# A change to a kernel

A Trainium2 kernel in raw Bass. Each change is traced through the code before it is run; then its result is given, and at the end why.

## The inputs

From the reference program:

~~~python
D_MODEL = 2048
BATCH = 1
SEQ = 256
DEPTH = 1
N_META = 16
CONV_W = D_MODEL // 2
N_CONV_GROUPS = 16
CONV_K = 3
RWKV_W = D_MODEL // 2
HEAD_N = 64
N_RWKV_HEADS = RWKV_W // HEAD_N
DECAY_LORA = 96
AAA_LORA = 96
GATE_LORA = 256
D_FF = 5632
FFN_K = 3
RMS_EPS = 1e-6
GN_EPS = 64e-5
DECAY_SCALE = math.exp(-0.5)
CONV_COLS = 3 * CONV_W
RWKV_COLS = 3 * RWKV_W + DECAY_LORA + AAA_LORA + GATE_LORA
IN_COLS = CONV_COLS + RWKV_COLS
N_MIXERS = 4
HEAD_DIM = 64
N_HEADS = D_MODEL // HEAD_DIM
N_KV_HEADS = N_HEADS // 4
GQA_GROUP = N_HEADS // N_KV_HEADS
WINDOW = 128
Q_BLOCK = 128
DIFF_HEADS = D_MODEL // (2 * HEAD_DIM)
DIFF_V_DIM = 2 * HEAD_DIM
HGRN_HEAD_DIM = 128
HGRN_HEADS = D_MODEL // HGRN_HEAD_DIM
HGRN_CHUNK = 64
IDX_HEADS = 16
IDX_DIM = 64
TOPK_MAX = 256
CONV_WIDTH = 3
NUM_BUCKETS = 32
MAX_DISTANCE = 128
N_SWA = len(range(0, DEPTH, N_MIXERS))
N_DIFF = len(range(1, DEPTH, N_MIXERS))
N_HGRN = len(range(2, DEPTH, N_MIXERS))
SWA_IN = sum(SWA_SPLITS)
def setup_inputs(seed=0):
    out = dict(first_inputs(seed))
    for name, value in second_inputs(seed + 1).items():
        if name != "x":
            out[name + "_2"] = value
    return out
def setup_inputs(seed=0):
    import zlib
    import numpy as np
    out = dict(_drawn_inputs(seed))
    spreads = {}
    factors = {'w_decay_up': 8.0, 'k_k': 7.489, 'ln_x_b': 3.223, 'swa_sinks_2': 5.346}
    for name, (base, spread) in spreads.items():
        noise = np.random.default_rng([zlib.crc32(name.encode()), seed]).standard_normal(out[name].shape)
        drawn = base * np.exp(spread * noise) if base else spread * noise
        out[name] = __import__('jax').numpy.asarray(drawn.astype(out[name].dtype))
    for name, factor in factors.items():
        out[name] = (out[name] * factor).astype(out[name].dtype)
    return out
~~~

## The kernel

This version passes the check below. Parts that the changes do not touch are left out, as marked.

~~~python
import math
from contextlib import ExitStack
import numpy as np
import concourse.bass as bass
from concourse import mybir
F32 = mybir.dt.float32
F32R = mybir.dt.float32r
ALU = mybir.AluOpType
ACT = mybir.ActivationFunctionType
P = 128
D = 2048
KT = D // P
SEQ = 256
N_META = 16
L = SEQ + N_META
# ... lines 16 to 21 left out
N_HEADS = 32
# ... lines 23 to 26 left out
MASKED = -1e30
# ... lines 28 to 30 left out
PROJECTIONS = [("w_in", 13, 8), ("w_out", 4, 8), ("gate_up", 22, 8), ("down", 4, 22),
               ("in2", 6, 8), ("out2", 4, 8), ("up2", 22, 8), ("down2", 4, 22)]
FIRST, GROUPS, CHUNKS = {}, {}, {}
_n = 0
for _name, _g, _c in PROJECTIONS:
    FIRST[_name], GROUPS[_name], CHUNKS[_name] = _n, _g, _c
    _n += _g * _c
N_CHUNKS = _n
RING = 4
# ... lines 40 to 42 left out
for _name, _w in [("g_pre_mix", KT), ("g_post_mix", KT), ("g_pre_ffn", KT), ("g_post_ffn", KT),
                  ("norm0", KT), ("norm1", KT), ("norm2", KT), ("norm3", KT), ("mu", 28), ("w0", RT),
# ... lines 45 to 64 left out
FIRST_FILL = 7 * 8
# ... lines 66 to 78 left out
WEAVE_FIRST = FIRST["in2"] + 24
# ... lines 80 to 88 left out
WOVEN_OUT = (_n - 48) // 2
# ... lines 90 to 100 left out
def program(nc, d):
    with ExitStack() as ctx:
        def sem(name):
            return ctx.enter_context(nc.semaphore(name))
# ... lines 105 to 115 left out
        raw = persistent("raw", [P, RING, 2, 512])
        wh = persistent("wh", [P, RING, 2, 512], F32R)
        wl = persistent("wl", [P, RING, 2, 512], F32R)
# ... lines 119 to 135 left out
        h = region("h", [P, KT, L], 0)
        xh = region("xh", [P, KT, L], 17408, F32R)
        xl = region("xl", [P, KT, L], 34816, F32R)
        x2 = region("x2", [P, KT, 2, SEQ], 17408, F32R)
# ... lines 140 to 161 left out
        table = region("table", [32, N_HEADS], 82816)
        onehot = region("onehot", [32, 384], 160448)
        maskrow = region("maskrow", [32, 384], 161984)
        erow = region("erow", [32, 384], 163520)
# ... lines 166 to 190 left out
        mix = region("mix", [P, KT, LG], 116000)
# ... lines 192 to 198 left out
        mixf = region("mixf", [P, KT, SEQ], 52224)
        qf = region("qf", [P, KT, SEQ], 52224)
# ... lines 201 to 204 left out
        yy = region("yy", [P, KT, 2, SEQ], 113664, F32R)
# ... lines 206 to 209 left out
        pt = region("pt", [P, 2, 6, QB], 158784)
        _o = [LENT + 16 * L]
        small = []
        for name, shape in (("sinks", [P, N_HEADS]), ("nsinks", [P, N_HEADS]), ("negmax", [P, 2, 2, 2]),
                            ("rowsum", [P, 2, 2, 2]), ("rdenom", [P, 2, 2, 2])):
            small.append(at(name, shape, F32, _o[0]))
            _o[0] += 4 * int(np.prod(shape[1:]))
        sinks, nsinks, negmax, rowsum, rdenom = small
        mix2 = region("mix2", [P, KT, SEQ], 52224)
        ps = ctx.enter_context(nc.psum_tensor("ps", [P, 8, 512], F32))
        landed = [sem(f"landed{i}") for i in range(RING)]
        high_ready, low_ready, chunk_used = sem("high_ready"), sem("low_ready"), sem("chunk_used")
# ... lines 222 to 227 stand in the diff
        x_high, x_low, h_ready = sem("x_high"), sem("x_low"), sem("h_ready")
        sq_ready, sq_added = sem("sq_ready"), sem("sq_added")
        last_sq, scaled_ready, eps_ready = sem("last_sq"), sem("scaled_ready"), sem("eps_ready")
        tile_done = sem("tile_done")
        ss_done, root_ready, rstd_ready = sem("ss_done"), sem("root_ready"), sem("rstd_ready")
        group_read = sem("group_read")
        cv_ready, sg_ready, av_ready, act_high, act_low = (sem("cv_ready"), sem("sg_ready"), sem("av_ready"),
                                                           sem("act_high"), sem("act_low"))
        dve_step, z_edge_zero = sem("dve_step"), sem("z_edge_zero")
        yv_ready, y_high, y_low = sem("yv_ready"), sem("y_high"), sem("y_low")
        z_ready = sem("z_ready")
# ... lines 239 to 272 left out
        SUMS = [("w_in", L), ("w_out", LG), ("gate_up", LG), ("down", SEQ),
                ("in2", SEQ), ("out2", SEQ), ("up2", SEQ), ("down2", SEQ)]
        SUM = {name: s for s, (name, _) in enumerate(SUMS)}
# ... lines 276 to 278 left out
        SQUARES = {name: KT - 4 if name in OUTPUTS else KT for name in SUM}
        SQ0 = {name: sum(SQUARES[x] for x, _ in SUMS[:s]) for name, s in SUM.items()}
# ... lines 281 to 288 left out
        XSPLIT = {"w_in": 0, "gate_up": 1, "in2": 2, "up2": 3}
# ... lines 290 to 307 left out
        HEAD_ROWS = [slice(0, HEAD), slice(HEAD, P)]
        block = ctx.enter_context(nc.Block())
        @block.sync
        def _(sp):
            def tiles_in(j):
                sp.dma_start(h[:, 2 * j:2 * j + 2, :], d["ht"][:, 2 * j:2 * j + 2, :]).then_inc(h_landed[j], 16)
            constants = [(ones, "ones", consts), (table, "table", consts), (onehot, "onehot", consts),
                         (maskrow, "maskrow", consts), (ident, "ident", consts), (bones, "bones", consts),
                         (aup, "aup", lora_landed), (wdu, "wdu", lora_landed), (reset, "reset", lora_landed),
                         (lmask, "lmask", lora_landed), (gmask, "gmask", lora_landed), (identc, "identc", lora_landed),
                         (center, "center", lora_landed)]
            for name, groups, chunks in PROJECTIONS:
                weights = d[name]
                first = FIRST[name]
                if first == 0:
                    for j in range(RING):
                        if j == 1:
# ... lines 325 to 333 stand in the diff
                        sp.dma_start(raw[:, n % RING], weights[n]).then_inc(landed[n % RING], 16)
                        if n < 2 * RING:
                            tiles_in(n)
                            continue
                        for dst, src, sem_of in later[0:2]:
                            sp.dma_start(dst[:], d[src]).then_inc(sem_of, 16)
                        later = later[2:]
                        if n == 3 * RING - 1:
                            sp.dma_start(vec[:, KT:N_VEC], d["vec"][:, KT:N_VEC]).then_inc(vec_rest, 16)
                start = 4 if first == 0 else 0
                with sp.Fori(start, groups * chunks // RING) as i:
                    for j in range(RING):
                        sp.wait_ge(low_ready, i * RING + (first + j - RING + 1))
                        sp.dma_start(raw[:, j], weights[i * RING + j]).then_inc(landed[j], 16)
            for k in range(0, KT, 4):
                sp.wait_ge(h_ready, 16 * 3 + k + 4)
                sp.dma_start(d["out"][:, k:k + 4, :], h[:, k:k + 4, TU:L]).then_inc(stored, 16)
            sp.wait_ge(stored, 16 * 4)
        @block.gpsimd
        def _(pool):
# ... lines 354 to 360 left out
            for s, (name, n) in enumerate(SUMS):
                q0 = SQ0[name]
# ... lines 363 to 384 left out
                else:
                    with pool.Fori(1, KT // 2 - 2) as i:
# ... lines 387 to 390 left out
                    scale(KT - 1)
                    add(KT - 4, 0)
                    add(KT - 3, 1)
                    add(KT - 2, 0)
                    add(KT - 1, 1)
# ... lines 396 to 405 left out
                if s:
                    continue
# ... lines 408 to 422 left out
            for k in range(1, KT, 2):
                pool.tensor_tensor(mixf[:, k], mixf[:, k], rstd_post[:, 0:SEQ], ALU.mult).then_inc(scaled_ready, 1)
        @block.scalar
        def _(act):
            def high(n, slot):
                if not isinstance(n, int):
                    act.wait_ge(landed[slot], (n - slot) * (16 // RING) + 16)
                    act.wait_ge(chunk_used, n - (RING - 1))
                else:
                    act.wait_ge(landed[slot], 16 * (n // RING + 1))
                    if n >= RING:
                        act.wait_ge(chunk_used, n - RING + 1)
                act.activation(wh[:, slot], raw[:, slot], ACT.Copy).then_inc(high_ready, 1)
            def highs(first, count, slot=0):
                if isinstance(first, int):
                    count = clamp(first, count)
                for c in range(count):
                    high(first + c, (slot + c) % RING)
            def clamp(first, count):
                return max(0, min(count, N_CHUNKS - first))
            def square(src, index, n):
                if index >= 2:
                    act.wait_ge(sq_added, index - 1)
                act.activation(sq[:, index % 2, 0:n], src, ACT.Square).then_inc(sq_ready, 1)
            def take_root(name):
                act.wait_ge(ss_done, SUM[name] + 1)
                for b, col, t, n in sum_parts(name):
                    last = act.activation(root[:, t:t + n], ps[:, b, col:col + n], ACT.Sqrt, scale=1.0 / D, bias=eps[:, 0:1])
                last.then_inc(root_ready, 1)
# ... lines 452 to 469 stand in the diff
                        highs(4 + c - 3, 1, (c - 3) % RING)
                if first:
                    highs(first + 16, 1)
# ... lines 473 to 479 stand in the diff
                    x = OUTPUTS.index(name)
                    for k in range(4):
                        if k < 3:
                            act.wait_ge(tile_done, 3 * x + k + 1)
                        else:
                            act.wait_ge(chunk_used, FIRST[name] + 4 * CHUNKS[name])
                        act.activation(sq_last[:, k, 0:n], ps[:, 4 + k, 0:n], ACT.Square).then_inc(last_sq, 1)
                    highs(kept(name), 1, kept(name) % RING)
                    return
                if name in WIDE:
                    b = 4 * (g % 2)
                    act.wait_ge(chunk_used, FIRST[name] + (g + 1) * CHUNKS[name])
                    act.activation(second[:], ps[:, b:b + 4, SEQ:2 * SEQ], ACT.Copy).then_inc(second_ready, 1)
                act.wait_ge(group_read, G0[name] + g + 1)
                for k in range(4 * g, 4 * g + 4):
                    square(src[:, k, :], SQ0[name] + k, n)
            def kept(name):
                return min(FIRST[name] + 4 * CHUNKS[name] + RING - 1, N_CHUNKS)
            def plain(name, evacuate, skipped=0, stops={}, ahead=0, late=0):
                first, per = FIRST[name], CHUNKS[name]
                for g in range(skipped, GROUPS[name]):
# ... lines 501 to 510 left out
                    highs(start, head, start % RING)
# ... lines 512 to 515 left out
                    else:
                        highs(start + head, count - head, (start + head) % RING)
# ... lines 518 to 520 left out
                evacuate(GROUPS[name] - 1)
            def more(first, count):
                slot = first % RING
                with act.Fori(0, count // RING) as i:
                    highs(i * RING + first, RING, slot)
                highs(first + count // RING * RING, count % RING, slot)
            act.dma_start(h[:, 0:2, :], d["ht"][:, 0:2, :]).then_inc(h_landed[0], 16)
            act.dma_start(vec[:, 0:KT], d["vec"][:, 0:KT]).then_inc(vec_landed, 16)
            act.wait_ge(eps_ready, 2)
            act.activation(warmed[:, 1:2], eps[:], ACT.Sqrt)
            act.wait_ge(vec_landed, 16)
            def first_tile(k):
# ... lines 533 to 541 stand in the diff
            act.activation(z[:, 2:4, 1:L + 1], z[:, 2:4, 1:L + 1], ACT.Sigmoid).then_inc(pre_act, 1)
            def rates(half):
                act.wait_ge(pre_pe, 1 + half)
                for f in range(4 * half, 4 * half + 4):
                    last = act.activation(b_[:, f], ps[:, 4 + f % 4, 0:L], ACT.Sigmoid, bias=vcol("a0", f))
                last.then_inc(pre_act, 1)
            def decay_rates(half):
                act.wait_ge(pre_pe, 3 + half)
                for f in range(4 * half, 4 * half + 4):
                    last = act.activation(sw[:, f], ps[:, f % 4, 0:L], ACT.Sigmoid, bias=vcol("w0", f))
                last.then_inc(pre_act, 1)
            def lengths(half):
                act.wait_ge(pre_pe, 5 + half)
                act.activation(rkr[:, TILE_HALF[half]], ps[:, 4:8, 0:L], ACT.Sqrt).then_inc(pre_act, 1)
            highs(20, 2)
            rates(0)
            highs(22, 3, 2)
            rates(1)
            highs(25, 3, 1)
            highs(28, 2)
            decay_rates(0)
            highs(30, 3, 2)
# ... lines 564 to 566 left out
            highs(33, 3, 1)
            highs(36, 2)
            lengths(0)
            highs(38, 3, 2)
            lengths(1)
            highs(41, 3, 1)
# ... lines 573 to 579 left out
            highs(44, 8)
            act.wait_ge(pre_dve, 3)
            decays(0)
            highs(52, 8)
            def refill(s):
                g = ENDED.get(s - 2)
                if g in (9, 12):
                    half = (g - 9) // 3
                    act.wait_ge(yv_ready, half + 1)
                    act.activation(ych[:, TILE_HALF[half]], bg[:], ACT.Copy).then_inc(y_high, 1)
                for n in USED[s]:
                    high(n + RING, n % RING)
            def squares_of_y(c):
# ... lines 593 to 595 left out
                act.activation(kn[:, :, t0:t0 + n], b[:, :, 0:n], ACT.Copy).then_inc(ysq_ready, 1)
# ... lines 597 to 601 left out
            def gates(half):
                act.wait_ge(pre_pe, 7 + half)
                act.wait_ge(bk_ready, 2 * N_RC)
                act.activation(gate[:, TILE_HALF[half]], ps[:, 0:4, 0:LG], ACT.Copy)
                for f in range(4 * half, 4 * half + 4):
                    last = act.activation(gatew[:, f], ps[:, f % 4, 0:LG], ACT.Copy, scale=vcol("ln_w", f))
                last.then_inc(pre_act, 1)
            for c in range(N_RC):
                n, t0 = CHUNK_LENGTHS[c], T0[c]
                refill(SLOT[c, "gram"])
                if c < LAST:
                    act.wait_ge(k_turned, c + 1)
                    act.activation(kt[:], bank(6), ACT.Copy).then_inc(kt_ready, 1)
                act.wait_ge(vb_turned, c + 1)
                act.activation(vb[:], bank(4), ACT.Copy).then_inc(vb_ready, 1)
                if c < LAST:
                    act.wait_ge(b_turned, c + 1)
                    act.activation(bt[:], bank(5), ACT.Copy).then_inc(bt_ready, 1)
                refill(SLOT[c, "turn"])
                for l in range(1, LEVELS[c]):
                    act.wait_ge(q_done, inner(c, l))
                    act.activation(qb[:], bank(4), ACT.Copy).then_inc(q_ready, 1)
                    if l == 1:
                        act.wait_ge(z_done, c + 1)
                        act.activation(zb[:], bank(7), ACT.Copy).then_inc(zb_ready, 1)
# ... lines 627 to 637 left out
                act.activation(ub[:], bank(7), ACT.Copy).then_inc(u_ready, 1)
                refill(SLOT[c, "update"])
                act.wait_ge(y_done, c + 1)
                act.activation(kn[:, :, t0:t0 + n], bank(4)[:, :, 0:n], ACT.Copy).then_inc(y_ready, 1)
# ... lines 642 to 646 left out
            act.activation(yrh[:, :, 0:TA - TG], yg[:, :, 0:TA - TG], ACT.Copy).then_inc(y_high, 1)
# ... lines 648 to 652 left out
            act.activation(yrh[:, :, TA - TG:LG], yg[:, :, TA - TG:LG], ACT.Copy).then_inc(y_high, 1)
# ... lines 654 to 659 left out
            def feed_forward(name, block2):
                first = FIRST[name]
# ... lines 662 to 667 left out
                def activated(p):
                    act.wait_ge(av_ready, p + P0 + 1)
                    act.activation(acth[:, bass.ds(p * 4, 4), :], av[:], ACT.Copy).then_inc(act_high, 1)
                def low_halves(p, half):
# ... lines 672 to 674 left out
                    act.activation(ups[half][:], ps[:, 4 * half:4 * half + 4, SEQ:2 * SEQ], ACT.Copy).then_inc(ups_ready, 1)
                def pair(p):
                    if block2:
                        highs(p * 16 + (first + 12), 1)
                        low_halves(p, 0)
                        highs(p * 16 + (first + 13), 2, 1)
                        gated(p)
                        highs(p * 16 + (first + 15), 6, 3)
                        low_halves(p, 1)
                        highs(p * 16 + (first + 21), 3, 1)
                    else:
                        highs(p * 16 + (first + 12), 3)
                        gated(p)
                        highs(p * 16 + (first + 15), 9, 3)
                    activated(p)
                    highs(p * 16 + (first + 24), 4)
                highs(first + 19, 1, 3)
                gated(0)
                highs(first + 20, 4)
                activated(0)
                highs(first + 24, 4)
# ... lines 696 to 707 left out
            highs(FIRST["in2"] + 19, 4, 3)
            act.wait_ge(v_turned, 1)
            act.activation(vt[:], ps[:, 4:6, :], ACT.Copy).then_inc(vt_ready, 1)
            highs(FIRST["in2"] + 23, 5, 3)
# ... lines 712 to 723 left out
            def turn_out(i):
# ... lines 725 to 727 left out
                act.activation(pt[:, i % 2].rearrange("p t q -> p (t q)"),
                               ps[:, 6:8, :].rearrange("p b n -> p (b n)")[:, 0:6 * QB], ACT.Copy).then_inc(pt_ready, 1)
            def out_high(i):
                act.wait_ge(o_done, i + 1)
                act.activation(y2h[:, i], ps[:, 7, SEQ:2 * SEQ], ACT.Copy).then_inc(o_high, 1)
# ... lines 733 to 741 left out
                    turn_out(i - 1)
                for n in WEAVE_USED[i][0]:
                    high(n + RING, n % RING)
            for n in WEAVE_USED[-1][1]:
                high(n + RING, n % RING)
            plain("out2", lambda g: mix_group("out2", g, mix2, SEQ), ahead=WOVEN_OUT)
            take_root("out2")
            opening("up2", lambda k: residual_tile("up2", k, TU, "norm2", 32))
            feed_forward("up2", True)
            plain("down2", lambda g: mix_group("down2", g, mixf, SEQ), ahead=8)
            take_root("down2")
# ... lines 753 to 758 stand in the diff
            def lows(first, count, slot=0):
                for c in range(count):
                    low(first + c, (slot + c) % RING)
            def clamp(first, count):
                return max(0, min(count, N_CHUNKS - first))
            def more(first, count):
                slot = first % RING
                with dve.Fori(0, count // RING) as i:
                    lows(i * RING + first, RING, slot)
                lows(first + count // RING * RING, count % RING, slot)
            def inverse_root(name, dst):
# ... lines 770 to 773 left out
            def x_low_tile(name, k, t0, gain):
                n = TOKENS[name]
                dve.wait_ge(x_high, 16 * XSPLIT[name] + k + 1)
                high, low = x_halves(name)
                dve.scalar_tensor_tensor(low[:, k, 0:n], h[:, k, t0:t0 + n], vcol(gain, k), high[:, k, 0:n].bitcast(F32),
                                         ALU.mult, ALU.subtract).then_inc(x_low, 1)
            def opening(name, tile, finish):
                first = FIRST[name]
                for c in range(8):
                    tile(2 * c)
                    tile(2 * c + 1)
                    if c == 7:
                        finish()
                    if first:
                        if c >= 2:
# ... lines 789 to 795 stand in the diff
                        lows(4 + c - 3, 1, (c - 3) % RING)
# ... lines 797 to 803 stand in the diff
                for g in range(skipped, GROUPS[name]):
                    start = first + g * per + RING
                    count = clamp(start, per)
                    if g == 0:
                        start, count = start + ahead, count + late - ahead
                    if g == 1:
                        start, count = start + late, count - late
                    if name in OUTPUTS and g == GROUPS[name] - 1:
                        count = min(count, per - 1)
                    head = min(count, 1)
                    lows(start, head, start % RING)
                    if g and g - 1 not in stops:
# ... lines 816 to 823 left out
                        lows(start + head, count - head, (start + head) % RING)
                    if g in stops:
                        evacuate(g)
                        stops[g]()
                evacuate(GROUPS[name] - 1)
            def group_full(name, g):
                ahead = {("w_out", 0): 4, ("in2", 0): 6}.get((name, g), 0)
                dve.wait_ge(chunk_used, FIRST[name] + (g + 1) * CHUNKS[name] + ahead)
            def banks(g, t, n):
                b = 4 * (g % 2)
                return ps[:, b:b + 4, t:t + n]
            dve.wait_ge(vec_landed, 16)
# ... lines 836 to 848 stand in the diff
                if g == 0:
                    dve.wait_ge(z_edge_zero, 1)
                dve.tensor_tensor(z[:, 4 * g:4 * g + 4, 1:L + 1], ps[:, b:b + 4, 0:L], over(rstd[:, 0:L], 4),
                                  ALU.mult).then_inc(group_read, 1)
            def z_shift(g):
                dve.wait_ge(group_read, g + 1)
                if g:
                    dve.wait_ge(z_ready, g)
                dve.tensor_tensor(zd[:], z[:, 4 * g:4 * g + 4, 0:L], z[:, 4 * g:4 * g + 4, 1:L + 1],
                                  ALU.subtract).then_inc(dve_step, 1)
                dve.wait_ge(dve_step, steps.add())
                for k in range(4 * g, 4 * g + 4):
# ... lines 861 to 897 left out
                                         ALU.mult).then_inc(dve_step, 1)
                dve.wait_ge(dve_step, steps.add())
                dve.scalar_tensor_tensor(b_[:, :, t0:t0 + n], kn[:, :, t0:t0 + n], -1.0, b_[:, :, t0:t0 + n], ALU.mult,
                                         ALU.mult).then_inc(keys_ready, 1)
            def factors(c):
                n, t0 = CHUNK_LENGTHS[c], T0[c]
                dst = fac[c % 2]
                dve.wait_ge(exp_ready, 2 * c + 2)
                dve.wait_ge(keys_ready, c + 1)
                if n < C:
                    dve.memset(dst[:, :, :, n:C], 0.0)
                dve.tensor_copy(pend[:, c], pe1[:, :, n])
                dve.tensor_tensor(dst[:, :, 0, 0:n], kn[:, :, t0:t0 + n], pe1[:, :, 0:n], ALU.mult)
# ... lines 911 to 920 stand in the diff
            lows(21, 7, 1)
            z_read(2)
            lows(28, 1)
            z_shift(2)
            lows(29, 2, 1)
            keys()
            lows(31, 5, 3)
            z_read(3)
            lows(36, 1)
            z_shift(3)
            lows(37, 2, 1)
            keys_by_rate()
# ... lines 933 to 970 left out
            def conv_rest(s):
                for age in range(4):
                    g = ENDED.get(s - 1 - age)
                    if g is None:
                        continue
# ... lines 976 to 1002 left out
                    elif part == 2 and age == 2:
                        dve.wait_ge(yv_ready, half + 1)
                        dve.wait_ge(y_high, half + 1)
                        dve.tensor_tensor(ycl[:, TILE_HALF[half]], bg[:], ych[:, TILE_HALF[half]].bitcast(F32),
                                          ALU.subtract).then_inc(y_low, 1)
# ... lines 1008 to 1132 left out
            dve.tensor_tensor(yrl[:, :, 0:TA - TG], yg[:, :, 0:TA - TG], yrh[:, :, 0:TA - TG].bitcast(F32),
                              ALU.subtract).then_inc(y_low, 1)
# ... lines 1135 to 1144 left out
            dve.tensor_tensor(yrl[:, :, TA - TG:LG], yg[:, :, TA - TG:LG], yrh[:, :, TA - TG:LG].bitcast(F32),
                              ALU.subtract).then_inc(y_low, 1)
            refill(s + 1)
            def mix_out(name, dst, n):
                def evacuate(g):
                    if g == 3:
# ... lines 1151 to 1154 left out
                        kept = FIRST[name] + 4 * CHUNKS[name] + RING - 1
# ... lines 1156 to 1168 left out
            def residual_tile(name, src, n, t0, post_gain, base):
                def tile(k):
                    if k % 2 if name is None else k not in (0, 2):
                        turn = base // 16 * (KT - 2)
# ... lines 1173 to 1183 left out
            def last_low(name, t0, gain, base):
                def finish():
                    dve.wait_ge(h_ready, base + KT)
                    x_low_tile(name, KT - 1, t0, gain)
# ... lines 1188 to 1207 left out
            def feed_forward(name, block2):
                first = FIRST[name]
# ... lines 1210 to 1256 left out
                def split(p):
                    dve.wait_ge(av_ready, p + P0 + 1)
                    dve.wait_ge(act_high, p + P0 + 1)
                    dve.tensor_tensor(actl[:, bass.ds(p * 4, 4), :], av[:], acth[:, bass.ds(p * 4, 4), :].bitcast(F32),
                                      ALU.subtract).then_inc(act_low, 1)
# ... lines 1262 to 1300 left out
            lows(FIRST["in2"] + 17, 4, 1)
            evacuate_in2(1)
            lows(FIRST["in2"] + 21, 6, 1)
# ... lines 1304 to 1329 left out
            def out_low(i):
                dve.wait_ge(o_high, i + 1)
                dve.tensor_tensor(y2l[:, i], ps[:, 7, SEQ:2 * SEQ], y2h[:, i].bitcast(F32), ALU.subtract).then_inc(o_low, 1)
            for i in range(N_PAIRS + 2):
# ... lines 1334 to 1337 left out
                if i < N_PAIRS:
# ... lines 1339 to 1344 left out
                    if i == 0:
                        low(FIRST["in2"] + 27, 3)
# ... lines 1347 to 1365 left out
            for k in range(KT):
                tile(k)
        @block.tensor
        def _(pe):
            def group(name, g, parity, moving, n, before=None):
                per = CHUNKS[name]
                chunks_of(name, g * per + FIRST[name], (FIRST[name] + parity * per) % RING, parity, moving, n,
                          range(per), before)
            def last_group(name, moving, n):
                per = CHUNKS[name]
                n0 = FIRST[name] + 3 * per
                pe.wait_ge(group_read, G0[name] + 2)
                for c in range(per):
                    pe.wait_ge(low_ready, n0 + c + 1)
                    slot = (n0 + c) % RING
                    order = [(kk, m) for kk in range(2) for m in range(4)]
                    if c == per - 1:
                        order = [(kk, m) for m in range(4) for kk in range(2)]
                    for kk, m in order:
                        k = 2 * c + kk
                        hi, lo = moving(k)
                        out = ps[:, 4 + m, 0:n]
                        w_high, w_low = wh[:, slot, kk, m * P:(m + 1) * P], wl[:, slot, kk, m * P:(m + 1) * P]
                        pe.matmul(out, w_high, hi, start=(k == 0), stop=False)
                        pe.matmul(out, w_high, lo, start=False, stop=False)
                        last = pe.matmul(out, w_low, hi, start=False, stop=(k == 2 * per - 1))
# ... lines 1392 to 1401 stand in the diff
                        if before:
                            before(k)
                        hi, lo = moving(k)
                        for m in range(4):
                            out = ps[:, 4 * parity + m, 0:n]
                            w_high, w_low = wh[:, slot, kk, m * P:(m + 1) * P], wl[:, slot, kk, m * P:(m + 1) * P]
                            if lo is None:
                                pe.matmul(ps[:, 4 * parity + m, :], w_high, hi.rearrange("p s n -> p (s n)"),
                                          start=(k == 0), stop=False)
                                last = pe.matmul(out, w_low, hi[:, 0], start=False, stop=(k == 2 * per - 1))
                                continue
                            pe.matmul(out, w_high, hi, start=(k == 0), stop=False)
                            pe.matmul(out, w_high, lo, start=False, stop=False)
                            last = pe.matmul(out, w_low, hi, start=False, stop=(k == 2 * per - 1))
                    last.then_inc(chunk_used, 1)
# ... lines 1417 to 1419 left out
            def square_sum(name):
                output = name in OUTPUTS
                if output:
                    pe.wait_ge(group_read, G0[name] + 3)
                pe.wait_ge(sq_added, SQ0[name] + SQUARES[name])
                for b, col, t, n in sum_parts(name):
                    last = pe.matmul(ps[:, b, col:col + n], ones[:], sq_sum[:, t:t + n], start=True, stop=not output)
                if output:
                    n = TOKENS[name]
                    for k in range(4):
                        pe.wait_ge(last_sq, 4 * (OUTPUTS.index(name)) + k + 1)
                        last = pe.matmul(ps[:, 0, 0:n], ones[:], sq_last[:, k, 0:n], start=False, stop=(k == 3))
                last.then_inc(ss_done, 1)
                if output and name != "down2":
                    spare(23)
            def whole(name, moving, halves, n, before):
                for parity in range(2):
                    pe.wait_ge(group_read, G0[name] + parity - 1)
                    group(name, parity, parity, moving, n, None if parity else before)
                pe.wait_ge(group_read, G0[name] + 1)
                group(name, 2, 0, moving, n)
                last_group(name, halves, n)
                square_sum(name)
            def open_two(name, moving, n):
                for x, (g, c) in enumerate(TWO):
                    at_chunk = FIRST[name] + x
                    chunks_of(name, at_chunk, at_chunk % RING, g, moving[g], n[g], range(c, c + 1),
                              None if g else tile_ready(name))
                    if (g, c) == (0, 7):
                        square_sum(name)
            def x_of(n):
                return lambda k: (xh[:, k, 0:n], xl[:, k, 0:n])
            def tile_ready(name):
                return lambda k: pe.wait_ge(x_low, 16 * XSPLIT[name] + k + 1)
# ... lines 1454 to 1465 stand in the diff
                    for k in range(parts):
                        last = pe.matmul(ps[:, b + i, 0:n], lhs(f, k), rhs(f, k), start=(k == 0), stop=(k == parts - 1))
                last.then_inc(pre_pe, 1)
            def head_lengths(half):
                for i in range(4):
                    for rows in HEAD_ROWS:
                        last = pe.matmul(ps[rows, 4 + i, 0:L], bones[rows, rows], rkr[rows, 4 * half + i, :], start=True, stop=True)
                last.then_inc(pre_pe, 1)
            def decay_up(f, k):
                return wdu[:, f * P:(f + 1) * P]
            def rate_up(f, k):
                return aup[:, f * P:(f + 1) * P]
# ... lines 1478 to 1484 stand in the diff
            pe.wait_ge(z_ready, 1)
            pe.wait_ge(group_read, 2)
            per_tile(4, 0, rate_up, lambda f, k: z[0:LORA, 1, 1:L + 1], L)
            piece(2, 2, 5)
            pe.wait_ge(pre_act, 3)
            per_tile(4, 1, rate_up, lambda f, k: z[0:LORA, 1, 1:L + 1], L)
            piece(2, 5, 8)
            pe.wait_ge(pre_act, 4)
            piece(3, 0, 2)
            pe.wait_ge(group_read, 3)
            per_tile(0, 0, decay_up, lambda f, k: z[0:LORA, 0, 1:L + 1], L)
            piece(3, 2, 5)
            pe.wait_ge(pre_act, 5)
            per_tile(0, 1, decay_up, lambda f, k: z[0:LORA, 0, 1:L + 1], L)
            piece(3, 5, 8)
            pe.wait_ge(pre_act, 6)
            piece(4, 0, 2)
# ... lines 1502 to 1504 left out
            piece(4, 2, 5)
            pe.wait_ge(pre_act, 8)
            head_lengths(1)
            piece(4, 5, 8)
            pe.wait_ge(pre_act, 9)
            group("w_in", 5, 1, x_of(L), L)
            pe.wait_ge(group_read, 5)
            group("w_in", 6, 0, x_of(L), L)
# ... lines 1513 to 1518 left out
            def fill(s):
                for x in FILL[s]:
                    n, kk = FIRST_FILL + x // 2, x % 2
# ... lines 1522 to 1532 left out
                    if kk == 0:
                        pe.wait_ge(low_ready, n + 1)
                    for m in range(4):
                        out = ps[:, m, 0:width]
                        w_high, w_low = wh[:, n % RING, kk, m * P:(m + 1) * P], wl[:, n % RING, kk, m * P:(m + 1) * P]
                        pe.matmul(out, w_high, hi, start=(k == 0), stop=False)
                        pe.matmul(out, w_high, lo, start=False, stop=False)
                        last = pe.matmul(out, w_low, hi, start=False, stop=(x < 96 and k == KT - 1))
                    if kk:
                        last.then_inc(chunk_used, 1)
            def heads(b, terms, done, n=C, rows=C):
                for f in range(RT):
                    for x, (lhs, rhs) in enumerate(terms):
                        for e in range(2):
                            last = pe.matmul(ps[64 * e:64 * e + rows, b, C * f:C * f + n], lhs(f)[HEAD_ROWS[e]],
# ... lines 1548 to 1559 left out
            def over_heads(b, lhs, rhs, c, done):
                n = CHUNK_LENGTHS[c]
                for f in range(RT):
                    for rows in HEAD_ROWS:
                        last = pe.matmul(ps[rows, b, C * f:C * f + n], lhs[rows, rows], rhs(f)[rows], start=True, stop=True)
# ... lines 1565 to 1596 left out
            for c in range(N_RC):
# ... lines 1598 to 1624 left out
                heads(4, [(lambda f: z[:, 20 + f, 1 + t0:1 + t0 + n], lambda f: identc[:])], vb_turned, rows=n)
# ... lines 1626 to 1663 left out
            chunks_of("w_out", FIRST["w_out"] + 4, 0, 1, y_of, LG, range(0, 4))
            pe.wait_ge(y_low, 4)
            chunks_of("w_out", FIRST["w_out"] + 8, 0, 0, y_of, LG, range(4, 8))
            chunks_of("w_out", FIRST["w_out"] + 12, 0, 1, y_of, LG, range(4, 8))
            pe.wait_ge(group_read, G0["w_out"] + 1)
            group("w_out", 2, 0, y_of, LG)
            last_group("w_out", y_of, LG)
            square_sum("w_out")
            def feed_forward(name):
# ... lines 1673 to 1683 left out
                with pe.Fori(1, PAIRS) as p:
                    pe.wait_ge(group_read, 2 * p + (r0 - 1))
                    group(name, 2 * p, 0, first, n)
                    pe.wait_ge(group_read, 2 * p + r0)
                    group(name, 2 * p + 1, 1, second, SEQ)
            def down(name, p0):
                whole(name, lambda k: (act2[:, k], None), lambda k: (act2[:, k, 0], act2[:, k, 1]), SEQ,
# ... lines 1691 to 1693 left out
            open_two("in2", (x_of(SEQ), x_of(SEQ)), (SEQ, SEQ))
            def in2_piece(g, c0, c1):
                n0 = FIRST["in2"] + 8 * g + c0
                chunks_of("in2", n0, n0 % RING, 0, x_of(SEQ), SEQ, range(c0, c1))
# ... lines 1698 to 1706 left out
            def fill_attention(part):
                for x in part:
                    n, kk = WEAVE_FIRST + x // 2, x % 2
                    if kk == 0:
                        pe.wait_ge(low_ready, n + 1)
# ... lines 1712 to 1721 left out
                    for m in range(4):
                        w_high, w_low = wh[:, n % RING, kk, m * P:(m + 1) * P], wl[:, n % RING, kk, m * P:(m + 1) * P]
                        if x >= 48:
                            pe.matmul(ps[:, m, :], w_high, yy[:, k].rearrange("p s n -> p (s n)"), start=(k == 0), stop=False)
                            last = pe.matmul(ps[:, m, 0:SEQ], w_low, yy[:, k, 0], start=False, stop=(k == KT - 1))
                            continue
                        pe.matmul(ps[:, m, 0:SEQ], w_high, hi, start=(k == 0), stop=False)
                        pe.matmul(ps[:, m, 0:SEQ], w_high, lo, start=False, stop=False)
                        last = pe.matmul(ps[:, m, 0:SEQ], w_low, hi, start=False, stop=(k == KT - 1))
                    if kk:
                        last.then_inc(chunk_used, 1)
            def scores(i):
# ... lines 1734 to 1740 left out
                for b, (q0, cols) in enumerate(((0, slice(0, QB)), (QB, slice(QB, 384)))):
                    for e in range(2):
                        rows = HEAD_ROWS[e]
                        last = pe.matmul(ps[:, 4 + e, cols], qf[rows, i, q0:q0 + QB], kf[rows, g2, 0:QB + q0], start=True, stop=True)
# ... lines 1745 to 1777 left out
            n0 = FIRST["out2"] + WOVEN_OUT
            chunks_of("out2", n0, n0 % RING, 0, lambda k: (yy[:, k], None), SEQ, range(WOVEN_OUT, 8),
                      lambda k: pe.wait_ge(o_low, k + 1))
            pe.wait_ge(o_low, N_PAIRS)
            group("out2", 1, 1, lambda k: (yy[:, k], None), SEQ)
            pe.wait_ge(group_read, G0["out2"] + 1)
            group("out2", 2, 0, lambda k: (yy[:, k], None), SEQ)
            last_group("out2", lambda k: (yy[:, k, 0], yy[:, k, 1]), SEQ)
            square_sum("out2")
# ... lines 1787 to 1790 left out
def _chunks(w):
    rows, cols = w.shape
    w = w.reshape(rows // 256, 2, P, cols // 512, 512)
# ... lines 1794 to 1801 left out
def _constants():
# ... lines 1803 to 1819 left out
    onehot = (np.arange(32)[:, None] == bucket[None, :]) & ok[None, :]
    maskrow = np.broadcast_to(np.where(ok, 0.0, MASKED), (32, 384))
    return {"ident": np.eye(P), "ones": np.ones((P, P)), "bones": same_head, "lmask": lmask, "gmask": gmask,
            "identc": identc, "center": center, "reset": reset, "onehot": onehot, "maskrow": maskrow}
_OUT = (P, KT, SEQ)
def kernel(**inputs):
# ... lines 1826 to 1829 left out
    conv, rwkv = a["w_in"][:, :3 * RW], a["w_in"][:, 3 * RW:]
# ... lines 1831 to 1850 left out
    arrays = {
        "ht": hidden.T.reshape(KT, P, L).transpose(1, 0, 2),
        "w_in": _chunks(np.concatenate(columns, axis=1)), "w_out": w_out, "gate_up": opened(_chunks(gate_up)),
# ... lines 1854 to 1857 left out
        "table": a["rel_bias_table_2"], "sinks": np.broadcast_to(a["swa_sinks_2"][0], (P, N_HEADS)),
# ... lines 1859 to 1870 left out
~~~

## The check

Each version is built for the chip and then run in the instruction-level simulator with its race detector on. The run must end, and the outputs must be finite and agree with the reference within bounds. A version can fail by a data race, a semaphore race, a deadlock, NaN or inf, wrong values, a read of memory that it has not written, or a refusal by the build. The simulator fills memory that was never written with NaN and refuses most reads of bytes that still belong to an earlier tile. The race detector takes semaphore waits and drains, with what follows from them, as order. Queue order serves between TensorE's matmuls and transposes, except in the row-tile case below; on another engine it does not order a compute instruction's write after an earlier compute instruction's read, whatever the distance. It also counts as data races, when nothing orders them, two engines on one PSUM bank and 32-partition quadrant, reads included; two matmuls from different row tiles of one tiling mode into one bank and quadrant; and two Pool instructions in which different Q7 cores both read or both write the same 16 partitions, the cores being counted from each operand's start partition. A wait on an engine's compute instruction covers its earlier compute instructions. Most reads of SBUF or PSUM bytes last written under another tensor's name are refused, padding included.

## Change 1, to the kernel above

~~~diff
--- before.py
+++ after.py
@@ -222,6 +222,7 @@
         vec_landed, consts, h_again, lora_landed = sem("vec_landed"), sem("consts"), sem("h_again"), sem("lora_landed")
         h_landed = [sem(f"h_landed{i}") for i in range(8)]
         vec_rest, spare_ready = sem("vec_rest"), sem("spare_ready")
+        half_landed, half_high, half_low = sem("half_landed"), sem("half_high"), sem("half_low")
         bias_stored, bias_landed, erow_ready, sinks_landed = (sem("bias_stored"), sem("bias_landed"),
                                                               sem("erow_ready"), sem("sinks_landed"))
         bias_mm = sem("bias_mm")
@@ -325,9 +326,12 @@
                             sp.wait_ge(h_landed[0], 16)
                         if j >= 2:
                             sp.wait_ge(landed[j - 2], 16)
+                        if j == 0:
+                            sp.dma_start(raw[:, 0, 0], weights[0, :, 0]).then_inc(half_landed, 16)
+                            sp.dma_start(raw[:, 0, 1], weights[0, :, 1]).then_inc(landed[0], 16)
+                            continue
                         sp.dma_start(raw[:, j], weights[j]).then_inc(landed[j], 16)
-                        if j:
-                            tiles_in(j)
+                        tiles_in(j)
                     later = constants
                     for n in range(RING, 4 * RING):
                         sp.wait_ge(low_ready, n - RING + 1)
@@ -452,18 +456,24 @@
             def x_tile(name, k, t0, gain):
                 n = TOKENS[name]
                 act.activation(x_halves(name)[0][:, k, 0:n], h[:, k, t0:t0 + n], ACT.Copy, scale=vcol(gain, k)).then_inc(x_high, 1)
-                square(h[:, k, t0:t0 + n], SQ0[name] + k, n)
+                if FIRST[name]:
+                    square(h[:, k, t0:t0 + n], SQ0[name] + k, n)
             def opening(name, tile):
                 first = FIRST[name]
                 for c in range(8):
                     tile(2 * c)
+                    if c == 0 and first == 0:
+                        act.wait_ge(half_landed, 16)
+                        act.activation(wh[:, 0, 0], raw[:, 0, 0], ACT.Copy).then_inc(half_high, 1)
                     tile(2 * c + 1)
                     if first:
                         if c >= 2:
                             highs(first + 2 * c, 2, 2 * c % RING)
                         continue
                     if c == 0:
-                        highs(0, 2)
+                        act.wait_ge(landed[0], 16)
+                        act.activation(wh[:, 0, 1], raw[:, 0, 1], ACT.Copy).then_inc(high_ready, 1)
+                        highs(1, 1, 1)
                     elif c < 3:
                         highs(1 + c, 1, 1 + c)
                     else:
@@ -473,7 +483,11 @@
                     take_root(name)
                     highs(first + 17, 2, 1)
                 else:
-                    highs(9, 3, 1)
+                    for k in range(KT):
+                        square(h[:, k], k, L)
+                        if k in (3, 7, 11):
+                            highs(9 + k // 4, 1, (9 + k // 4) % RING)
+                    highs(12, 4)
                     take_root(name)
             def mix_group(name, g, src, n):
                 if g == 3:
@@ -533,9 +547,9 @@
                 act.wait_ge(h_landed[k // 2], 16)
                 x_tile("w_in", k, 0, "g_pre_mix")
             opening("w_in", first_tile)
+            highs(16, 4)
             act.wait_ge(erow_ready, 1)
             act.dma_start(scratch, erow[:]).then_inc(bias_stored, 16)
-            highs(12, 8)
             act.wait_ge(vec_rest, 16)
             act.wait_ge(z_ready, 1)
             act.activation(z[:, 0, 1:L + 1], z[:, 0, 1:L + 1], ACT.Tanh).then_inc(pre_act, 1)
@@ -753,6 +767,8 @@
         @block.vector
         def _(dve):
             steps = Count()
+            def half_split(kk):
+                dve.tensor_tensor(wl[:, 0, kk], raw[:, 0, kk], wh[:, 0, kk].bitcast(F32), ALU.subtract).then_inc((half_low, low_ready)[kk], 1)
             def low(n, slot):
                 dve.wait_ge(high_ready, n + 1)
                 dve.tensor_tensor(wl[:, slot], raw[:, slot], wh[:, slot].bitcast(F32), ALU.subtract).then_inc(low_ready, 1)
@@ -789,7 +805,9 @@
                             lows(first + 2 * c, 2, 2 * c % RING)
                         continue
                     if c == 0:
-                        lows(0, 2)
+                        dve.wait_ge(high_ready, 1)
+                        half_split(1)
+                        lows(1, 1, 1)
                     elif c < 3:
                         lows(1 + c, 1, 1 + c)
                     else:
@@ -797,7 +815,7 @@
                 if first:
                     lows(first + 16, 1)
                 else:
-                    lows(9, 3, 1)
+                    lows(9, 7, 1)
                 inverse_root(name, rstd)
             def plain(name, evacuate, skipped=0, stops={}, middles={}, ahead=0, late=0):
                 first, per = FIRST[name], CHUNKS[name]
@@ -836,13 +854,10 @@
             def first_tile(k):
                 dve.wait_ge(h_landed[k // 2], 16)
                 x_low_tile("w_in", k, 0, "g_pre_mix")
+                if k == 0:
+                    dve.wait_ge(half_high, 1)
+                    half_split(0)
             opening("w_in", first_tile, lambda: None)
-            dve.wait_ge(consts, 16 * 6)
-            dve.wait_ge(bias_mm, 1)
-            for b in range(2):
-                last = dve.tensor_tensor(erow[:, 192 * b:192 * (b + 1)], ps[0:32, 2 + b, L:L + 192],
-                                         maskrow[:, 192 * b:192 * (b + 1)], ALU.add)
-            last.then_inc(erow_ready, 1)
             def z_read(g):
                 group_full("w_in", g)
                 b = 4 * (g % 2)
@@ -911,10 +926,16 @@
                 dve.tensor_tensor(dst[:, :, 1, 0:n], z[:, 12:20, 1 + t0:1 + t0 + n], pe1[:, :, 1:n + 1],
                                   ALU.mult).then_inc(fac_ready, 1)
             z_read(0)
-            lows(12, 1)
+            lows(16, 1)
             dve.wait_ge(vec_rest, 16)
             z_shift(0)
-            lows(13, 7, 1)
+            dve.wait_ge(consts, 16 * 6)
+            dve.wait_ge(bias_mm, 1)
+            for b in range(2):
+                last = dve.tensor_tensor(erow[:, 192 * b:192 * (b + 1)], ps[0:32, 2 + b, L:L + 192],
+                                         maskrow[:, 192 * b:192 * (b + 1)], ALU.add)
+            last.then_inc(erow_ready, 1)
+            lows(17, 3, 1)
             z_read(1)
             lows(20, 1)
             z_shift(1)
@@ -1392,10 +1413,11 @@
                         if c == per - 1 and kk and m < 3:
                             last.then_inc(tile_done, 1)
                     last.then_inc(chunk_used, 1)
-            def chunks_of(name, n0, slot0, parity, moving, n, rows, before=None):
+            def chunks_of(name, n0, slot0, parity, moving, n, rows, before=None, whole=True):
                 per = CHUNKS[name]
                 for c in rows:
-                    pe.wait_ge(low_ready, n0 + (c - rows[0] + 1))
+                    if whole:
+                        pe.wait_ge(low_ready, n0 + (c - rows[0] + 1))
                     slot = (slot0 + c - rows[0]) % RING
                     for kk in range(2):
                         k = 2 * c + kk
@@ -1454,12 +1476,13 @@
             pe.wait_ge(spare_ready, 1)
             for _ in range(20):
                 pe.matmul(ps[:, 7, 0:P], sq_last[:, 0, 0:P], sq_last[:, 0, 0:P], start=True, stop=True)
-            group("w_in", 0, 0, x_of(L), L, tile_ready("w_in"))
-            pe.wait_ge(consts, 16 * 6)
-            square_sum("w_in")
-            for b in range(2):
-                last = pe.matmul(ps[0:32, 2 + b, L:L + 192], table[:], onehot[:, 192 * b:192 * (b + 1)], start=True, stop=True)
-            last.then_inc(bias_mm, 1)
+            pe.wait_ge(half_low, 1)
+            def tile_and_half(k):
+                pe.wait_ge(x_low, k + 1)
+                if k == 1:
+                    pe.wait_ge(low_ready, 1)
+            chunks_of("w_in", 0, 0, 0, x_of(L), L, range(0, 1), tile_and_half, False)
+            chunks_of("w_in", 1, 1, 0, x_of(L), L, range(1, 8), tile_ready("w_in"))
             def per_tile(b, half, lhs, rhs, n, parts=1):
                 for i in range(4):
                     f = 4 * half + i
@@ -1478,7 +1501,13 @@
             def piece(g, c0, c1):
                 n0 = 8 * g + c0
                 chunks_of("w_in", n0, n0 % RING, g % 2, x_of(L), L, range(c0, c1))
-            group("w_in", 1, 1, x_of(L), L)
+            piece(1, 0, 6)
+            pe.wait_ge(consts, 16 * 6)
+            square_sum("w_in")
+            for b in range(2):
+                last = pe.matmul(ps[0:32, 2 + b, L:L + 192], table[:], onehot[:, 192 * b:192 * (b + 1)], start=True, stop=True)
+            last.then_inc(bias_mm, 1)
+            piece(1, 6, 8)
             pe.wait_ge(group_read, 1)
             piece(2, 0, 2)
             pe.wait_ge(lora_landed, 16 * 7)
~~~

### Trace

1. The hunks, in order.
- Three new semaphores: `half_landed`, `half_high`, `half_low`.
- SP: chunk 0 is loaded as `raw[:, 0, 0]` (`half_landed`) and `raw[:, 0, 1]` (`landed[0]`).
- ACT `x_tile`: no `square` for `w_in`. `opening`: `wh[:, 0, 0]` and `wh[:, 0, 1]` are copied separately (`half_high`, `high_ready`).
- ACT: the 16 squares move after the loop, with highs 9, 10, 11 between them, then `highs(12, 4)` and `take_root`.
- ACT: `highs(16, 4)` now precedes the `erow_ready` wait; `highs(12, 8)` is removed.
- DVE: `half_split` writes `wl[:, 0, kk]`; `lows(9, 7, 1)` precedes `inverse_root`.
- DVE: the `erow` block (reads `ps[0:32, 2:4, 272:464]`) moves behind `z_shift(0)`; lows 16 and 17 to 19 are renumbered.
- PE: `chunks_of` gains `whole`; group 0 is split into chunk 0 and chunks 1 to 7.
- PE: `square_sum("w_in")` and the bias matmuls move between `piece(1, 0, 6)` and `piece(1, 6, 8)`.

2. Chunk 0 halves. Is each half ordered from DMA to matmul?
- Half 0: ACT waits `half_landed` 16 and increments `half_high`. DVE waits `half_high` 1 and increments `half_low`. PE waits `half_low` 1.
- Half 1: ACT waits `landed[0]` 16 and increments `high_ready` to 1. DVE waits `high_ready` 1, and `half_split(1)` takes `low_ready` to 1. `tile_and_half(1)` waits `low_ready` 1 before the kk=1 matmuls.
- Counts: `landed[0]` still gets 16 for chunk 0, and `high_ready` and `low_ready` still gain one per chunk.
- Reuse: SP reloads slot 0 at n=4 after `low_ready` 1. That increment is on `half_split(1)`, which follows `half_split(0)` on DVE, and a wait covers the engine's earlier instructions. `high(4)` waits `chunk_used` 1.
- The operands are slices of existing tensors with the dtypes of `low`. `weights[0, :, 0]` is [128, 512], matching `raw[:, 0, 0]`. The waits above close both halves.

3. Chunk numbering.
- ACT: 0, 1, 2, 3, then `highs(4 + c - 3, ...)` for c=3..7 gives 4 to 8. k=3, 7, 11 give 9, 10, 11 in slots 1, 2, 3. Then come 12 to 15, 16 to 19 and `highs(20, 2)`.
- DVE: 0 to 8, then 9 to 15 from slot 1, 16 in slot 0, 17 to 19, 20. Both sequences are gapless.

4. Can the new order block?
- `high(15)` waits `chunk_used` 12, meaning chunk 11 is done. PE runs chunks 8 to 13 in `piece(1, 0, 6)` before `square_sum`. These need `low_ready` up to 14, which DVE gives before `inverse_root`.
- `square_sum` waits `sq_added` 16. `square(k)` waits `sq_added` k-1. Pool lines 363 to 384 are left out. The last squares stand behind `high(11)` on ACT, which waits `chunk_used` 8, and PE gives that before `square_sum`.
- `take_root` follows `high(15)`, so lows 14 and 15 are reachable before `inverse_root`.
- `z_read(0)` waits `chunk_used` 8. `low(16)` needs `high(16)`, which waits `chunk_used` 13. ACT issues it after `take_root` and before the `erow_ready` wait.
- `high(19)` waits `chunk_used` 16, given by `piece(1, 6, 8)`. Its DMA needs `low_ready` 16. The DMA of chunk 18 needs 15.
- ACT then waits `erow_ready`, which DVE gives after `z_shift(0)`. The `vec` DMA at n=11 needs `low_ready` 8, and the six `consts` DMAs go at n=8 to 10. No cycle appears in the printed lines.

5. The squares' read of `h`. `square(h[:, k], k, L)` runs after `first_tile` has waited on every `h_landed[k // 2]` on ACT. `sq[:, index % 2]` keeps its `sq_added` wait, so reuse of both buffers stays guarded.

6. Where does the `w_in` square sum land? `sum_parts` is left out, so its bank cannot be read. For output projections the printed code accumulates in `ps[:, 0, 0:n]` after `group_read`. For `w_in`, ACT's `take_root` read happens while PE runs chunks 14 and 15 into banks 4 to 7. `open_two` runs `square_sum` between accumulating groups in banks 0 to 7, which points to spare columns of finished banks 0 to 3. DVE's `z_read(0)` follows `inverse_root`, and `piece(2, 0, 2)` follows `group_read` 1, so the root read is closed on those banks. A `start=True` there clears bits only, and group 0 has finished.

7. The bias matmuls write banks 2 and 3, partitions 0 to 31. Do they collide with `z_read(0)`, which reads banks 0 to 3?
- Before the change, DVE waited `bias_mm` ahead of `z_read(0)`. That wait has now moved behind it.
- `z_read(0)` is ordered after `ss_done` (through the root chain) and after `chunk_used` 16 at most. `low(15)` waits `high_ready` 16, and `high(15)` waits only `chunk_used` 12. `group_full` waits 8.
- The bias matmuls are issued after the `ss_done` matmul and after chunk 13. None of these waits names an instruction at or after them.
- Lines 770 to 773 of `inverse_root` and the unprinted waits are left out. The printed lines give no order between the bias write and this read. Likewise `take_root` may overlap it if the sum sits in bank 2 or 3, but that pairing has the same issue order as before.

8. The moved `erow` read. What orders it against PE's next writes into banks 2 and 3?
- Before: `erow` preceded `z_read(0)` on DVE, so `pe.wait_ge(group_read, 1)` covered it.
- After: DVE order is `z_read(0)` (increments `group_read` to 1), `low(16)`, `z_shift(0)`, the `erow` adds, then `lows(17, 3, 1)`.
- PE after `group_read` 1 runs `piece(2, 0, 2)`. Chunk 16 waits only `low_ready` 17, given by `low(16)`, which precedes the `erow` adds. With parity 0 it writes `ps[:, m, 0:272]` for m=0..3 on all 128 partitions, starting with `start=True` at k=0.
- Chunk 17 waits `low_ready` 18, which follows `erow`, but that comes too late for chunk 16.
- In the other direction, DVE's waits before `erow` are `vec_rest`, `group_read` 1, `dve_step`, `consts` and `bias_mm` 1. `bias_mm` is earlier on PE than chunk 16. `high_ready` 17 implies `chunk_used` 14 only, through `ss_done`.
- So PE writes of chunk 16 into banks 2 and 3, quadrant 0, and DVE reads of `ps[0:32, 2 + b, 272:464]` are unordered. The columns are disjoint, but the Trainium skill, PSUM — Partial Sum Buffer, states that two engines on one bank and quadrant collide even at disjoint columns, and the check counts that as a data race. Lines 861 to 897 of `z_shift` are partly left out; nothing printed there waits on `chunk_used` 17.

9. Weighing. Steps 2 to 5 close the split load, the numbering and the deadlock question. Step 7 shows the bias matmuls unordered against `z_read(0)` on banks 2 and 3, which would be met first. Step 8 shows a second unordered pair, chunk 16 against the `erow` read, resting only on printed waits and independent of schedule. Either is a PSUM bank conflict. The forecast is a data race.

Verdict before the run: it fails with a data race (chance of passing: 7 in 100).

### Result

The version failed with a data race.

~~~text
PsumBankConflict: PSUM bank conflict (core 0): DVE READ(ps) and the earlier PE WRITE(ps) both use PSUM bank 2, partitions 0-31, and nothing orders them: the earlier instruction is PE instruction #359 and engine DVE is only synchronized with PE instructions through #358.
Prior Instruction I-6265 :  PE Matmult out=[dt.float32@ps_set+1296:[[4096, 32], [1, 192]]] in=[dt.float32@onehot_set:[[384, 32], [1, 192]], dt.float32@table_set:[[32, 32], [1, 32]]] start_tensor_calc=True stop_tensor_calc=True tile_size=(32, 32) tile_position=(0, 0) 
Current Instruction I-3264 : DVE TensorTensor wait:S[z_edge_zero]>=1 out=[dt.float32@z_set+1:[[7644, 128], [273, 4], [1, 272]]] in=[dt.float32@ps_set:[[4096, 128], [512, 4], [1, 272]], dt.float32@rstd_set:[[272, 128], [0, 4], [1, 272]]] op=AluOpType.mult  update:S[group_read]++1
~~~

## Trying a fix

Step 7 found it. Instruction #359 is the first bias matmul: `ps_set+1296` is 2*512 + 272, bank 2, column `L`. The DVE read is `z_read(0)`, synchronized only through #358. Waiting on `bias_mm` before `z_read(0)` closes this; step 8 requires the `erow` adds there too.

~~~diff
--- before.py
+++ after.py
@@ -859,4 +859,10 @@
                     half_split(0)
             opening("w_in", first_tile, lambda: None)
+            dve.wait_ge(consts, 16 * 6)
+            dve.wait_ge(bias_mm, 1)
+            for b in range(2):
+                last = dve.tensor_tensor(erow[:, 192 * b:192 * (b + 1)], ps[0:32, 2 + b, L:L + 192],
+                                         maskrow[:, 192 * b:192 * (b + 1)], ALU.add)
+            last.then_inc(erow_ready, 1)
             def z_read(g):
                 group_full("w_in", g)
@@ -930,10 +936,4 @@
             dve.wait_ge(vec_rest, 16)
             z_shift(0)
-            dve.wait_ge(consts, 16 * 6)
-            dve.wait_ge(bias_mm, 1)
-            for b in range(2):
-                last = dve.tensor_tensor(erow[:, 192 * b:192 * (b + 1)], ps[0:32, 2 + b, L:L + 192],
-                                         maskrow[:, 192 * b:192 * (b + 1)], ALU.add)
-            last.then_inc(erow_ready, 1)
             lows(17, 3, 1)
             z_read(1)
~~~

`bias_mm` now orders both bias writes before `z_read(0)`, and `group_read` 1 follows the `erow` adds, so chunk 16 waits for them. No cycle is visible: the bias matmuls need chunks up to 13, `consts` and the square sum, while `low(15)` precedes `inverse_root`. The split load, late squares and late sum stay. The remaining risk is the left-out `sum_parts`: a sum in bank 2 or 3 would let `take_root` meet the bias write, but that issue order is old. Chance of passing: 88 in 100.

The patched version passed the check.

The run confirms that `bias_mm` and the `erow` adds ahead of `z_read(0)` clear the check; the patched version was not run on a chip. The patch cures the fault by real order. It gives up the new place of the adds behind `z_shift(0)`. "step 8 requires the `erow` adds there too" is too strong: a PE wait for `erow_ready` before `piece(2, 0, 2)` would order that pair.

## Why change 1 failed

The rule is in the Trainium skill, PSUM — Partial Sum Buffer: two engines on one bank and quadrant need an order, even at disjoint columns. Before the change, the wait for `bias_mm` and the adds stood ahead of `z_read(0)` in DVE order, and that protected both pairs.

By that skill page, an overlap on a chip raises `PSUM_COLLISION` and can corrupt the read. No run shows whether the bias matmuls and `z_read(0)` overlap on a chip.

The trace in hindsight. Step 7 decided it: it named the bias matmuls against `z_read(0)`, and step 9 ranked that pair first.

One bound there is too loose to carry the conclusion: "after `chunk_used` 16 at most". The reach is chunk 13 (count 14) through `ss_done`, and count 12 by `high(15)`; a count of 16 would have covered the bias matmuls.

The message settles the doubt in step 7: no left-out line of `inverse_root` orders the pair. Step 6 guessed the banks of `sum_parts`; steps 4 and 8 rested partly on left-out Pool and `z_shift` lines, so "resting only on printed waits" in step 9 is too strong for the second pair.

The second pair, chunk 16 against the `erow` read (step 8), was not run alone. The patched version orders it: the adds precede `z_read(0)`, so `pe.wait_ge(group_read, 1)` covers them.

To carry over. When a block that carries a semaphore wait moves later on its engine, list the PSUM accesses it jumps over and check each against the matmuls that the wait covered, by bank and quadrant rather than by column. Check also which waits of other engines covered the block's own PSUM reads at its old place.
